# A change to a kernel

A Trainium2 kernel in raw Bass. Each change is traced through the code before it is run; then its result is given, and at the end why.

## The inputs

From the reference program:

~~~python
D_MODEL = 1024
BATCH = 1
SEQ = 512
DEPTH = 2
HEAD_DIM = 64
ROPE_THETA = 10000.0
EPS = 1e-6
NEG_INF = -1e30
Q_BLOCK = 128
MLA_HEADS = 8
MLA_Q_RANK = 256
MLA_KV_RANK = 128
MLA_NOPE_DIM = 64
MLA_ROPE_DIM = 32
MLA_V_DIM = 64
DIL_PATTERNS = ((128, 1), (512, 4), (2048, 16))
DIL_HEADS_PER_GROUP = 4
DIL_HEADS = DIL_HEADS_PER_GROUP * len(DIL_PATTERNS)
BAND_BLOCK = 128
NA_HEADS = 8
NA_KH = 8
NA_KW = 16
GRID_W = 64
N_BRANCH = 3
D_FF = -(-(8 * D_MODEL) // (3 * 256)) * 256
A_COLS = MLA_Q_RANK + MLA_KV_RANK + MLA_ROPE_DIM
B_COLS = 3 * DIL_HEADS * HEAD_DIM
C_COLS = 3 * NA_HEADS * HEAD_DIM
G_COLS = N_BRANCH * D_MODEL
IN_COLS = A_COLS + B_COLS + C_COLS + G_COLS
IN_SPLITS = (MLA_Q_RANK, MLA_Q_RANK + MLA_KV_RANK, A_COLS, A_COLS + B_COLS, A_COLS + B_COLS + C_COLS)
A_OUT = MLA_HEADS * MLA_V_DIM
B_OUT = DIL_HEADS_PER_GROUP * HEAD_DIM
C_OUT = NA_HEADS * HEAD_DIM
ATTN_W = D_MODEL // 2
N_Q_HEADS = ATTN_W // HEAD_DIM
N_KV_HEADS = N_Q_HEADS // 4
def setup_inputs(seed=0):
    out = dict(first_inputs(seed))
    for name, value in second_inputs(seed + 1).items():
        if name != "x":
            out[name + "_2"] = value
    return out
def setup_inputs(seed=0):
    import zlib
    import numpy as np
    out = dict(_drawn_inputs(seed))
    spreads = {}
    factors = {'g_mix': 8.0,
     'g_q': 8.0,
     'g_kv': 8.0,
     'rpb': 4.804,
     'g_ffn': 5.306,
     'g_final': 5.468,
     'b_ada_2': 8.0,
     'q_gain_2': 8.0,
     'k_gain_2': 8.0,
     'ln_b_2': 3.899}
    for name, (base, spread) in spreads.items():
        noise = np.random.default_rng([zlib.crc32(name.encode()), seed]).standard_normal(out[name].shape)
        drawn = base * np.exp(spread * noise) if base else spread * noise
        out[name] = __import__('jax').numpy.asarray(drawn.astype(out[name].dtype))
    for name, factor in factors.items():
        out[name] = (out[name] * factor).astype(out[name].dtype)
    return out
~~~

## The kernel

This version passes the check below. Parts that the changes do not touch are left out, as marked.

~~~python
from contextlib import ExitStack, contextmanager
import numpy as np
import concourse.bass as bass
from concourse import mybir
F32 = mybir.dt.float32
F32R = mybir.dt.float32r
ALU = mybir.AluOpType
ACT = mybir.ActivationFunctionType
AX_X = mybir.AxisListType.X
P = 128
T = 512
D = 1024
DC = D // P
DEPTH = 2
NQB = T // P
HALF_T = T // 2 + 2
HD = 64
# ... lines 18 to 24 left out
Q_RANK, KV_RANK, A_HEADS, NOPE, ROPE = 256, 128, 8, 64, 32
A_SCALE = (NOPE + ROPE) ** -0.5
HD_SCALE = HD ** -0.5
B_HEADS = 4
B_TILES = 3 * B_HEADS * HD // P
# ... lines 30 to 39 left out
A_COLS = Q_RANK + KV_RANK + ROPE
B_COL = A_COLS
C_COL = B_COL + 3 * 12 * HD
# ... lines 43 to 45 left out
B_Q, B_K, B_KREST = 0, 12, (16, 10, 17, 11)
# ... lines 47 to 51 left out
STEPS_1 = (2 + 3 + 2 + 1 + 6 + NQB * B_HEADS + 2 + NQB * C_HEADS + DC
# ... lines 53 to 56 left out
    def next(self, n=1):
        self.k += n
        return self.base + self.k
# ... lines 60 to 64 left out
        before = [(c.base, c.k) for c, _ in counts]
# ... lines 66 to 72 left out
def build(nc, d):
    ctx = ExitStack()
    with ctx:
        place = [-(-nc.sbuf_base // 32) * 32]
        def at(name, shape, offset, dt=F32):
            return nc.alloc_sbuf_tensor_at(name, shape, dt, offset=offset)
# ... lines 79 to 85 left out
        TILE = 4 * T
        x = own("x", [P, DC, T])
        h_at = room(2 * DC * TILE)
        h = at("h", [P, 2 * DC, T], h_at, F32R)
        dft = at("dft", [P, 2, NQB, HALF_T], h_at)
        raw = own("raw", [P, 2, UNIT])
        whi = own("whi", [P, 2, UNIT], F32R)
        wlo = own("wlo", [P, 2, UNIT], F32R)
        scr = room(12 * TILE)
        s32 = at("s32", [P, DC, T], scr)
        c3_hi = at("c3_hi", [P, 3, T], scr, F32R)
        c3 = at("c3", [P, 3, T], scr + 8 * TILE)
        c3_lo = at("c3_lo", [P, 3, T], scr + 8 * TILE, F32R)
        krt = at("krt", [P, T], scr + 11 * TILE)
        bias_c = at("bias_c", [P, 3, C_HEADS, C_WIN], scr)
        sg = at("sg", [P, DC, T], scr)
        ytmp = at("ytmp", [P, T], scr + 8 * TILE)
        cvu = at("cvu", [P, T], scr + 9 * TILE)
        cvy = at("cvy", [P, T], scr + 10 * TILE)
# ... lines 105 to 111 stand in the diff
        va_ = at("va", [P, NQB, A_HEADS * HD], hd + 16 * TILE)
        qc_ = at("qc", [P, C_TILES, T], hd)
        kc_ = at("kc", [P, C_HEADS, T], hd + 4 * TILE)
        vc_ = at("vc", [P, len(C_VSTART), C_HEADS * HD], hd + 12 * TILE)
        mg = at("mg", [P, 2 * DC, T], hd, F32R)
        rsb = at("rsb", [P, T], hd + 19 * TILE)
        lnsq = at("lnsq", [P, DC, T], hd)
        qk2 = at("qk2", [P, 5, T], hd)
        v2 = at("v2", [P, NQB, P], hd + 5 * TILE)
        aux = at("aux", [P, 8, T], hd + 6 * TILE)
        sqt = at("sqt", [P, 5, T], hd + 14 * TILE)
        ac = at("ac", [P, NQB, 2, 2, P], hd + 14 * TILE)
        fou = at("fou", [P, 2, T], hd)
        odd = at("odd", [P, 2, HALF_T], hd + 2 * TILE)
        y_at = room(20 * TILE)
        y = at("y", [P, 20, T], y_at, F32R)
        ada_acc = at("ada_acc", [P, 3, UNIT], y_at + Y_C[0] * TILE)
        places = [y_at + i * TILE for i in range(16, 20)] + [hd + i * TILE for i in (18, 19, 8, 9, 10, 11, 12)]
        q_parts = [at(f"q_parts{i}", [P, T], o, F32R) for i, o in enumerate(places[0:8])]
        k_lead = [at(f"k_lead{i}", [P, T], o, F32R) for i, o in enumerate(places[8:10])]
        prob = own("prob", [P, 2, 768])
        pt = own("pt", [P, 2, 768])
        prob_3 = at("prob_3", [P, 768], scr + 6 * TILE)
# ... lines 135 to 139 left out
        tmp = [pt_flat[:, i * T:(i + 1) * T] for i in range(3)]
        pt_3 = at("pt_3", [P, 768], scr + 3 * TILE)
        slots_b = [pt[:, 0, :], pt[:, 1, :], pt_3[:]]
        slots_a = [*tmp, at("pt_a", [P, T], y_at + 12 * TILE)[:]]
        slots_c = [pt_flat[:, i * C_WIN:(i + 1) * C_WIN] for i in range(3)]
        rope = own("rope", [P, 2, T])
        tab_at = room(2 * TILE)
# ... lines 147 to 176 left out
        out_b, out_c = rdens[:, B_HEADS * HD:], flat[:, 4 * C_WIN:]
        ps = [ctx.enter_context(nc.psum_tensor(f"ps{b}", [P, T], F32)) for b in range(8)]
# ... lines 179 to 186 left out
        bank_free = [sem(f"bank_free{b}") for b in range(2)]
# ... lines 188 to 208 left out
        fin_done = sem("fin_done")
# ... lines 210 to 219 left out
        swapped = [sem(f"swapped{s}") for s in range(2)]
        half_turned = sem("half_turned")
# ... lines 222 to 263 left out
        def b_order(ph, dst, src):
            return dst.rearrange("p f (i r) -> p f i r", r=4)[:, :, :, ph], src
# ... lines 266 to 284 left out
        def _(sp):
# ... lines 286 to 301 left out
            with repeat(sp, DEPTH, [(split_n[0], UNITS_1[0]), (split_n[1], UNITS_1[1]), (rope_n, 3),
                                    (kv_n, KV_GOT), (ada_n[0], 12), (ada_n[1], 12)]) as lay:
                def abc(first, pairs):
                    with repeat(sp, pairs, [(split_n[0], 1), (split_n[1], 1)]) as j:
                        for s in range(2):
                            load(s, d["w_abc"][lay, 2 * j + (first + s)])
# ... lines 308 to 311 left out
                sp.dma_start(rope[:], d["rope_b"]).then_inc(in_rope, 16)
# ... lines 313 to 326 left out
                for s in range(2):
                    load_ada(s, d["w_abc"][lay, 22 + s])
# ... lines 329 to 344 left out
                for part, n in enumerate(FF_PARTS):
# ... lines 346 to 352 left out
            sp.dma_start(rope[:], d["rope_2"]).then_inc(rope_in, 16)
# ... lines 354 to 382 left out
        def _(pool):
# ... lines 384 to 386 left out
            def cut(s, cols=UNIT):
                pool.wait_ge(landed[s], land_n[s].next(16))
                n = done_n[s].next()
                for first, free, made in ((0, half_used[s], half_split[s]), (HALF, unit_done[s], split[s])):
                    r = slice(first, first + cols // 2)
# ... lines 392 to 397 left out
            def ada(parts):
                for third, first, end in parts:
                    acc = ada_acc[:, third, :]
                    if third == 2:
                        pool.wait_ge(s_done, s_n.now() + NQB * B_HEADS)
                    for c in range(first, end):
# ... lines 404 to 408 left out
                        else:
                            pool.tensor_tensor(raw[:, s, :], raw[:, s, :], factor, ALU.mult).then_inc(ada_step, 1)
                            pool.wait_ge(ada_step, step_n.next())
                            pool.tensor_tensor(acc, acc, raw[:, s, :], ALU.add).then_inc(ada_used[s], 1)
            def pair_sums(src, ready, count):
                for c in range(0, DC - 2, 2):
                    pool.wait_ge(ready, count.next(2))
                    pool.tensor_tensor(lnsq[:, c], src[:, c], src[:, c + 1], ALU.add).then_inc(pair_ready, 1)
# ... lines 417 to 422 left out
            with repeat(pool, DEPTH, [(land_n[0], (UNITS_1[0] + 12) * 16), (land_n[1], (UNITS_1[1] + 12) * 16),
                                      (done_n[0], UNITS_1[0]), (done_n[1], UNITS_1[1]),
                                      (hi_n, 2 * sum(UNITS_1)), (step_n, 3 * (DC - 1)), (s_n, 80)]):
                pairs(B_TILES + 1)
                cut(0)
                cut(1, DC * HD)
                pairs(B_TILES // 2)
# ... lines 430 to 443 left out
                for part, n in enumerate(FF_PARTS):
# ... lines 445 to 457 left out
        def _(pe):
# ... lines 459 to 467 left out
            def tiles(bank, s, n, moving, rest, m=P, half=None, each=None, halfway=None):
                out = ps[bank][0:m, :]
                per = n // 2 if half is None else n
                for c in range(n):
                    part, k = (c // per, c % per) if half is None else (half, c)
                    w = slice(part * HALF + k * m, part * HALF + (k + 1) * m)
# ... lines 474 to 485 left out
            def unit(s, n, moving, rest, m=P, each=None, halfway=None, bank=None):
                if bank is None:
                    pe.wait_ge(bank_free[s], free_n[s].next())
# ... lines 489 to 498 left out
            def two_units(n, moving, rest, each, banks):
# ... lines 500 to 502 left out
                for c in range(n):
                    w = slice(c * P, (c + 1) * P)
# ... lines 505 to 518 left out
            def token_sums(chunks, bank=6, col=0, waits=None, first=True, last=True):
                for c, src in enumerate(chunks):
# ... lines 521 to 538 left out
            def attention(n_heads, scores, value, chunks, ring, slots, banks, o_banks, r_bank, o_read=None, between=None,
# ... lines 540 to 572 left out
                def reciprocals(qb):
# ... lines 574 to 576 left out
                    for hh in range(n_heads):
                        half = slice(HD * (hh % 2), HD * (hh % 2) + HD)
# ... lines 579 to 621 left out
            with repeat(pe, DEPTH, [(split_n[0], UNITS_1[0]), (split_n[1], UNITS_1[1]), (free_n[0], 55), (free_n[1], 55),
# ... lines 623 to 633 left out
                pairs(B_TILES - 1, DC, h_hi, h_lo)
# ... lines 635 to 637 left out
                fin_n.next(2 * B_TILES)
                def v_units(pairs_of_v, starts, banks, outputs=None, fill=lambda k: None, bank_read=lambda: None):
                    def turn_v(s):
                        pe.wait_ge(bank_free[s], free_v[s].next())
                        pe.wait_ge(fin_done, fin_n.next() + 1)
                        bank_read()
                        for c, k0 in enumerate(starts):
                            last = nc.tensor.transpose(ps[banks[c // 4]][:, c % 4 * P:(c % 4 + 1) * P],
                                                       tmp[s][:, k0:k0 + P], ident)
                        last.then_inc(post_done, 1)
                    free_v = [Count(), Count()]
                    for s in range(2):
                        free_v[s].base, free_v[s].k = free_n[s].base, free_n[s].k + s
                    with repeat(pe, pairs_of_v - 1, [(split_n[0], 1), (split_n[1], 1), (free_n[0], 1), (free_n[1], 1),
                                                     (free_v[0], 1), (free_v[1], 1), (fin_n, 2)]):
                        if outputs is not None:
                            pe.wait_ge(y_ready, outputs)
                        for s in (1, 0):
                            unit(s, DC, h_hi, h_lo)
                            turn_v(1 - s)
                            fill(1 - s)
                    unit(1, DC, h_hi, h_lo)
                    turn_v(0)
                    fill(2)
                    turn_v(1)
# ... lines 663 to 681 stand in the diff
                unit(0, DC, h_hi, h_lo, halfway=lambda: token_sums(sqa[2:3], bank=7).then_inc(nsum_done, 1))
                pe.wait_ge(fin_done, fin_n.now() + 2)
                pe.wait_ge(b_split, bs_n.next(2))
                pe.wait_ge(rs_ready, rs_n.next())
                spread(rs, AT_C, 6)
                spread(rs, AT_C + NQB, 7).then_inc(rsb_done, 1)
                c_n.next(3)
                def b_v_units(third_score):
                    v_units(B_TILES // 2, [c * P for c in range(NQB)], (7,),
                            fill=lambda k: third_score() if k == 2 else None,
                            bank_read=lambda: pe.wait_ge(c_ready, c_n.now()))
                attention(B_HEADS, b_scores, b_value, 6, ring_b, slots_b, (2, 4), (7,), 1, between=b_v_units, ready=v_read, behind=1)
                pe.wait_ge(c3_split, cs_n.next())
                a_banks = (0, 2, 3, 4, 5, 6, 7, 1)
                def products(out, *pairs_of):
                    for k, (left, right) in enumerate(pairs_of):
                        one_ = nc.tensor.matmul(out, left, right, start=(k == 0), stop=(k == len(pairs_of) - 1))
# ... lines 699 to 701 left out
                def hi_lo(cols, s, c):
                    w = slice(cols, cols + P)
# ... lines 704 to 730 left out
                for c in range(NQB):
# ... lines 732 to 736 left out
                    block_, uv = slice(c * P, (c + 1) * P), slice(HALF, UNIT)
# ... lines 738 to 773 left out
                pe.wait_ge(bank_free[1], free_n[1].now() + 1)
# ... lines 775 to 780 left out
                def c_scores(b, hh, bank):
                    if b == 0 and hh in (4, 6):
                        pe.wait_ge(bank_free[hh // 2 - 2], free_n[hh // 2 - 2].now() + 1)
# ... lines 784 to 813 left out
                for part, n in enumerate(FF_PARTS):
# ... lines 815 to 835 left out
            def mean_of(parts, bank, column=inv_d, between=()):
                for i, (part, sm, count) in enumerate(parts):
# ... lines 838 to 843 left out
            def norm_of_squares(between):
                parts = chunk_sums(lnsq, sq_ready, sq_n)
                for i, (part, sm, count) in enumerate(parts):
# ... lines 847 to 854 left out
            for lay in range(DEPTH):
# ... lines 856 to 873 left out
                def head_sums(t):
                    pe.wait_ge(bank_free[t % 2], free_0[t % 2] + t // 2 + 1)
# ... lines 876 to 888 left out
                pe.wait_ge(bank_free[1], free_0[1] + 3)
# ... lines 890 to 903 left out
                for t in range(5):
# ... lines 905 to 907 left out
                    if t >= 1:
                        pe.wait_ge(qn_ready, qn_n.next())
                        if t >= 3:
                            pe.wait_ge(fin_done, fin_n.now() + t + 1)
# ... lines 912 to 915 left out
                pe.wait_ge(fin_done, fin_n.now() + 6)
# ... lines 917 to 920 left out
                pe.wait_ge(fin_done, fin_n.now() + 2)
# ... lines 922 to 930 left out
                def gates_read():
                    pe.wait_ge(ch_used, chu_n.next(2))
                    for b in range(2):
                        pe.wait_ge(bank_free[b], free_n[b].now() + 1)
                def g_scores(qb, hh, bank):
                    group, block_of_q = hh // 4, slice(qb * P, (qb + 1) * P)
# ... lines 937 to 939 left out
                attention(8, g_scores, full_values(v2, lambda hh: (hh // 4) * HD), NQB, ring_3, tmp, (2, 3, 4), (7, 1), 5,
# ... lines 941 to 956 left out
                others = chunk_by_chunk(y2_done, y2_n, 4)
                y_hi, y_lo = y[:, 0:DC], y[:, DC:2 * DC]
                unit(0, DC, y_hi, y_lo, each=lambda c: (y_ready, y_n.now()) if c < 4 else others(c - 4))
                unit(1, DC, y_hi, y_lo)
                mean_of([(x[:, 0, :], bank_free[0], free_n[0].now() + 1)], 5, inv_p)
                pairs(DC // 2 - 1, DC, y_hi, y_lo)
                pe.wait_ge(sum_ready, sum_n.next())
                nc.tensor.matmul(ps[5][:], inv_d.to_broadcast([P, P]), tmp[2], start=True, stop=False)
                token_sums([tmp[2]], bank=4, last=False)
                pe.wait_ge(sum_ready, sum_n.next())
                token_sums([lnsq[:, 0]], bank=6, last=False)
                pe.wait_ge(bank_free[1], free_n[1].now() + 1)
# ... lines 969 to 977 left out
        def _(act):
# ... lines 979 to 985 left out
            def copy_out(s, dst, src, scale=1.0, func=ACT.Copy, m=P):
                act.wait_ge(unit_done[s], ud_n[s].next())
                nc.scalar.activation(dst, src, func, scale=scale).then_inc(bank_free[s], 1)
# ... lines 989 to 994 left out
            def next_input(gain):
                for c in range(DC):
                    act.wait_ge(bank_free[c % 2], free_n[c % 2].next())
# ... lines 998 to 1034 left out
            for i, sm in enumerate(in_x):
                r = slice(2 * i, 2 * i + 2)
                act.dma_start(x[:, r], d["xT"][:, r]).then_inc(sm, 16)
            act.dma_start(rope[:], d["rope_b"]).then_inc(in_rope, 16)
# ... lines 1039 to 1047 left out
            with repeat(act, DEPTH, [(ud_n[0], UNITS_1[0]), (ud_n[1], UNITS_1[1]), (free_n[0], 55), (free_n[1], 55), (var_n, 3),
                                     (post_n, 10), (fin_n, 22), (proj_n, 8), (c_n, 3), (kv_n, KV_STEPS - 1), (nm_n, 80),
                                     (t_n, 80), (on_n, 12), (r_n, 12), (gl_n, 3 * DC), (m_n, DC), (ff_n, FF_TILES)]):
                def rope_tiles(scale, times):
                    with repeat(act, times, [(ud_n[0], 1), (ud_n[1], 1), (fin_n, 2)]):
                        for s in range(2):
                            act.wait_ge(fin_done, fin_n.next())
                            act.wait_ge(unit_done[s], ud_n[s].next())
                            for half in range(4):
                                to, frm = 32 * half, 32 * (half ^ 1)
                                last = nc.scalar.activation(ps[4 + s][to:to + 32, :], ps[s][frm:frm + 32, :], ACT.Copy,
                                                            scale=scale)
                            last.then_inc(swapped[s], 1)
                def v_copies(times, parts):
                    with repeat(act, times, [(post_n, 2)]) as j:
                        for s in range(2):
# ... lines 1064 to 1066 left out
                                last = nc.scalar.activation(to, ps[bank][:, 0:n * P].rearrange("p (c e) -> p c e", e=P), ACT.Copy)
                            last.then_inc(fin_done, 1)
                    for s in range(2):
                        ud_n[s].next(times)
                    fin_n.next(2 * times)
                def latent(u):
                    act.wait_ge(unit_done[u % 2], ud_n[u % 2].next())
                    nc.scalar.activation(c3[:, u, :], ps[u % 2][:], ACT.Copy)
                    nc.scalar.activation(sqa[u], ps[u % 2][:], ACT.Square).then_inc(bank_free[u % 2], 1)
                latent(0)
                latent(1)
                root(NQB)
                def lead(src, to, halves):
                    for hh in range(B_HEADS):
                        r = slice(HD * (hh % 2), HD * (hh % 2) + HD)
                        for other in range(halves):
                            half = (hh + other) % 2
                            last = nc.scalar.activation(y[HD * half:HD * half + HD, to + hh, :], src[r, hh // 2, :], ACT.Copy)
                    last.then_inc(blead_ready, 1)
                rope_tiles(HD_SCALE, 3)
                lead(qb_, B_Q, 1)
                rope_tiles(1.0, 2)
                lead(kb_, B_K, 2)
                rope_tiles(1.0, 1)
                latent(2)
                ud_n[1].next()
                root(2 * NQB, AT_C)
                def y_block(at, n, order, src):
                    def out(qb, rest):
                        return order(qb, y[:, at[rest]:at[rest] + n, :],
                                     src[qb % len(src)][:, 0:n * P].rearrange("p (f q) -> p f q", q=P))
                    return out
                def latents_and_v():
                    v_copies(3, lambda cols: [(7, vb_[:, :, cols])])
                    for u in range(3):
                        act.wait_ge(c_ready, c_n.next())
                        nc.scalar.activation(c3_hi[:, u, :], c3[:, u, :], ACT.Copy).then_inc(c3hi_ready, 1)
                attention(B_HEADS, 768, lambda i: ring_b[i % 3], True, y_block(Y_B, 2, b_order, [out_b]), ring_b, slots_b, 1,
                          between=latents_and_v)
                for i, bank in ((2, 3), (3, 4), (6, 7), (7, 1)):
                    act.wait_ge(proj_done, proj_n.now() + i + 1)
                    pair = i % 2 + i // 4 * 2
                    nc.scalar.activation(qa_[0:NOPE, 2 * pair, :], ps[bank][0:NOPE, :], ACT.Copy)
                    nc.scalar.activation(qa_[0:NOPE, 2 * pair + 1, :], ps[bank][NOPE:P, :], ACT.Copy).then_inc(nope_got, 1)
# ... lines 1111 to 1128 left out
                with repeat(act, DC // 2, [(ud_n[0], 5), (ud_n[1], 5), (gl_n, 6), (m_n, 2)]) as j:
                    for e in range(2):
# ... lines 1131 to 1136 left out
                        nc.scalar.activation(mg[:, bass.ds(2 * j + e, 1), :].rearrange("p a t -> p (a t)"), tmp[e],
# ... lines 1138 to 1143 left out
                for part, n in enumerate(FF_PARTS):
                    with repeat(act, n, [(ud_n[0], 1), (ud_n[1], 1), (free_n[0], 1), (free_n[1], 1), (ff_n, 1)]) as j:
                        ud_n[0].next()
                        ud_n[1].next()
                        act.wait_ge(bank_free[0], free_n[0].next())
                        nc.scalar.activation(prob[:, 0, 0:T], tmp[1], ACT.Silu).then_inc(silu_ready, 1)
                        free_n[1].next()
                        act.wait_ge(ff_ready, ff_n.next())
                        nc.scalar.activation(y[:, bass.ds(j, 1), :].rearrange("p a t -> p (a t)"), tmp[0],
# ... lines 1153 to 1158 left out
            for lay in range(DEPTH):
# ... lines 1160 to 1171 left out
                for t, bank in enumerate((2, 3, 0, 1, 0)):
                    act.wait_ge(unit_done[t % 2], ud_n[t % 2].next())
                    nc.scalar.activation(qk2[:, t, :], ps[bank][:], ACT.Copy)
                    nc.scalar.activation(sqt[:, t, :], ps[bank][:], ACT.Square).then_inc(bank_free[t % 2], 1)
# ... lines 1176 to 1182 left out
                def lead(t):
                    act.wait_ge(fin_done, fin_n.next() + 2)
                    for g in range(2):
                        r = slice(HD * g, HD * g + HD)
                        if t < 4:
                            last = nc.scalar.activation(q_parts[2 * t + g][r, :], qk2[r, t, :], ACT.Copy)
                        else:
                            for half in range(2):
                                last = nc.scalar.activation(k_lead[g][HD * half:HD * half + HD, :], qk2[r, t, :], ACT.Copy)
                    last.then_inc(qhi_ready, 1)
                fin_n.next()
                for t in range(7):
                    gate(t)
                    if 1 <= t <= 5:
                        lead(t - 1)
# ... lines 1198 to 1206 left out
                attention(8, T, lambda i: ps[2 + i % 3][:], False, g_out, ring_3, tmp, 5, gated=True)
# ... lines 1208 to 1215 left out
                for m in range(DC):
                    act.wait_ge(bank_free[m % 2], free_n[m % 2].next())
# ... lines 1218 to 1226 left out
        def _(dve):
# ... lines 1228 to 1235 left out
            swap_n, turned_n = [Count(), Count()], Count()
# ... lines 1237 to 1241 left out
            def roots(cols, first=0, signal=True):
                r = slice(first, first + cols)
# ... lines 1244 to 1248 left out
                last = nc.vector.scalar_tensor_tensor(out=rs[:, r], in0=nt[:, r], scalar=1.5, in1=rs[:, r],
                                                      op0=ALU.add, op1=ALU.mult)
                last.then_inc(rs_ready, 1) if signal else step(last)
            def variance(bank, cols, first, width, eps):
                return nc.vector.tensor_scalar(var[:, first:first + cols], ps[bank][:, 0:cols], 1.0 / width, eps,
                                               ALU.mult, ALU.add)
# ... lines 1255 to 1267 left out
            def square(c):
                dve.wait_ge(sq_ready, sq_n.next())
                if c > 0:
                    added = nc.vector.tensor_tensor(s32[:, 0, :], s32[:, 0, :], s32[:, c, :], ALU.add)
# ... lines 1272 to 1275 left out
            def add_x(first, m):
                chunk = x[:, bass.ds(m, 1), :].rearrange("p a t -> p (a t)")
                dve.wait_ge(unit_done[first], ud_n[first].next())
                nc.vector.tensor_tensor(chunk, ps[first][:], chunk, ALU.add).then_inc(bank_free[first], 1)
# ... lines 1280 to 1335 left out
            for i, (sm, v) in enumerate([(split[0], 1), (split[1], 1), (unit_done[0], 1), (unit_done[1], 1),
                                         (half_split[0], 1), (half_split[1], 1), (half_used[0], 1), (half_used[1], 1),
                                         (bank_free[0], 1), (bank_free[1], 1), (fin_done, 2), (gl_ready, 3),
# ... lines 1339 to 1348 left out
            with repeat(dve, DEPTH, [(st_n, STEPS_1), (ud_n[0], UNITS_1[0]), (ud_n[1], UNITS_1[1]), (free_n[0], 55), (free_n[1], 55),
                                     (nsum_n, 3), (std_n, 3), (rsb_n, 4), (hhi_n, 2 * DC), (fin_n, 22), (rb_n, 3), (swap_n[0], 6), (swap_n[1], 6), (turned_n, 12), (ir_n, 16),
# ... lines 1351 to 1354 left out
                x_norm(NQB)
                token_scale(7)
                dve.wait_ge(in_rope, ir_n.next(16))
                for i in range(2):
                    step(nc.vector.tensor_tensor(rope[:, i, :], rope[:, i, :], rsb[:], ALU.mult))
                nc.vector.memset(dummy[:, 13:14], 0.0)
                def b_rope(dst, first, times, scale=1.0):
                    with repeat(dve, times, [(free_n[0], 1), (free_n[1], 1), (swap_n[0], 1), (swap_n[1], 1),
                                             (turned_n, 2)]) as j:
                        for s in range(2):
                            dve.wait_ge(swapped[s], swap_n[s].next())
                            nc.vector.scalar_tensor_tensor(out=tmp[s], in0=ps[s][:], scalar=scale, in1=rope[:, 0, :],
                                                           op0=ALU.mult, op1=ALU.mult).then_inc(bank_free[s], 1)
                            nc.vector.tensor_tensor(ps[4 + s][:], ps[4 + s][:], rope[:, 1, :], ALU.mult).then_inc(half_turned, 1)
                            dve.wait_ge(bank_free[s], free_n[s].next())
                            dve.wait_ge(half_turned, turned_n.next())
                            to = dst[:, bass.ds(2 * j + (first + s), 1), :].rearrange("p a (f i) -> p (a i) f", f=4)
# ... lines 1372 to 1377 stand in the diff
                        r = slice(HD * (hh % 2), HD * (hh % 2) + HD)
                        place, half = to(hh)
                        last = nc.vector.tensor_tensor(y[HD * half:HD * half + HD, place, :], src[r, hh // 2, :],
                                                       y[r, lead + hh, :].bitcast(F32), ALU.subtract)
                    last.then_inc(b_split, 1)
                fin_n.next(12)
                free_n[0].next()
# ... lines 1385 to 1396 stand in the diff
                dve.wait_ge(unit_done[1], ud_n[1].next(8))
                nc.vector.tensor_tensor(krt[64:96, :], ps[1][0:32, :], tab_a[0:32, 0, :], ALU.mult)
                nc.vector.tensor_tensor(prob_3[64:96, 0:T], ps[1][32:64, :], tab_a[32:64, 1, :],
                                        ALU.mult).then_inc(bank_free[1], 1)
                free_n[1].next()
                def two(tile, first):
                    return tile[:, first:first + 2 * NQB].rearrange("p (a b) -> p a b", a=2)
                def for_both(tile):
                    return tile[:, 0:NQB].unsqueeze(1).to_broadcast([P, 2, NQB])
                dve.wait_ge(nsum_done, nsum_n.next())
                nc.vector.tensor_scalar(var[:, AT_C:AT_C + NQB], ps[6][:, 0:NQB], 1.0 / Q_RANK, None, ALU.mult)
                nc.vector.tensor_scalar(var[:, AT_C + NQB:AT_C + 2 * NQB], ps[7][:, 0:NQB], 1.0 / KV_RANK, None, ALU.mult)
                step(nc.vector.tensor_tensor(rs2[:], rs[:, 0:NQB], rs[:, 0:NQB], ALU.mult))
                step(nc.vector.tensor_tensor(two(var, AT_C), two(var, AT_C), for_both(rs2), ALU.mult))
                nc.vector.tensor_scalar(var[:, AT_C:AT_C + 2 * NQB], var[:, AT_C:AT_C + 2 * NQB], EPS, None,
                                        ALU.add).then_inc(var_ready, 1)
                roots(2 * NQB, AT_C, signal=False)
                nc.vector.tensor_tensor(two(rs, AT_C), two(rs, AT_C), for_both(rs), ALU.mult).then_inc(rs_ready, 1)
                dve.wait_ge(bank_free[1], free_n[1].now())
                step(nc.vector.tensor_tensor(krt[64:96, :], krt[64:96, :], prob_3[64:96, 0:T], ALU.add))
# ... lines 1417 to 1419 left out
                for i, (g, bank) in enumerate(((16, 6), (17, 6), (18, 7))):
# ... lines 1421 to 1426 left out
                def v_scaled(times, order):
                    with repeat(dve, times, [(ud_n[0], 1), (ud_n[1], 1), (fin_n, 2)]):
                        for s in range(2):
                            dve.wait_ge(fin_done, fin_n.next())
                            dve.wait_ge(unit_done[s], ud_n[s].next())
                            to, frm = order(tmp[s], ps[s][:])
                            _, by = order(tmp[s], rsb[:])
                            nc.vector.tensor_tensor(to, frm, by, ALU.mult).then_inc(bank_free[s], 1)
# ... lines 1435 to 1439 left out
                def b_max(ph, hh, i):
                    m0 = (3 - ph) * P
                    masked = ring_b[i % 3]
                    nc.vector.tensor_tensor(masked[:, 0:T], ps[2 + 2 * (i % 2)][:], mask_b[:, m0:m0 + T], ALU.add)
                    step(nc.vector.tensor_tensor(masked[:, T:768], ps[3 + 2 * (i % 2)][:, 0:2 * P],
                                                 mask_b[:, 7 * P:9 * P], ALU.add))
# ... lines 1446 to 1451 left out
                attention(B_HEADS, 768, b_max, False, y_block(Y_B, 2, b_order, [out_b]), ring_b, slots_b, (7,), [out_b], 1,
# ... lines 1453 to 1456 left out
                for four, banks in enumerate(((0, 2), (5, 6))):
                    dve.wait_ge(proj_done, proj_n.now() + 4 * four + 2)
                    straight, turned = ps[banks[0]], tmp[four]
                    nc.vector.tensor_tensor(turned, ps[banks[1]][:], tab_a[:, 1, :], ALU.mult)
                    step(nc.vector.tensor_tensor(straight[:], straight[:], tab_a[:, 0, :], ALU.mult))
                    for e in range(4):
                        r = slice(32 * e, 32 * e + 32)
                        last = nc.vector.tensor_tensor(qa_[64:96, 4 * four + e, :], straight[r, :], turned[r, :], ALU.add)
# ... lines 1465 to 1479 left out
                nc.vector.tensor_tensor(mod_all[:, bass.ds(lay, 1), :], ps[3][:, 0:ADA_UNITS].unsqueeze(1),
                                        v2_all[:, bass.ds(lay, 1), 0:ADA_UNITS], ALU.add).then_inc(mod_got, 1)
                dve.wait_ge(bias_in, bias_n.next(16))
                def c_queries(first):
                    for t in range(2):
# ... lines 1485 to 1487 left out
                        nc.vector.scalar_tensor_tensor(out=to, in0=frm, scalar=HD_SCALE, in1=by, op0=ALU.mult,
                                                       op1=ALU.mult).then_inc(bank_free[t], 1)
                def c_keys(first):
                    for t in range(2):
                        dve.wait_ge(unit_done[t], ud_n[t].next())
                        for half in range(2):
                            r = slice(HD * half, HD * half + HD)
# ... lines 1495 to 1497 left out
                        last.then_inc(bank_free[t], 1)
                def c_max(b, hh, i):
                    step(nc.vector.tensor_tensor(ring_c[i % 4], ps[2 + i % 4][:, 0:C_WIN], bias_c[:, C_BIAS[b], hh, :], ALU.add))
# ... lines 1501 to 1511 left out
                with repeat(dve, DC // 2, [(ud_n[0], 5), (ud_n[1], 5), (sig_n, 6), (pr_n, 6), (mhi_n, 2), (st_n, 2)]) as j:
                    for e in range(2):
# ... lines 1514 to 1516 left out
                        t1, t2 = tmp[e], tmp[2]
# ... lines 1518 to 1524 left out
                        step(nc.vector.tensor_tensor(t1, t1, t2, ALU.add))
# ... lines 1526 to 1528 left out
                        nc.vector.tensor_tensor(t1, t1, t2, ALU.add).then_inc(m_ready, 1)
# ... lines 1530 to 1550 left out
                def feed_forward(j, banks):
                    dve.wait_ge(unit_done[0], ud_n[0].next())
                    nc.vector.tensor_tensor(tmp[1], ps[banks[0]][:], rsb[:], ALU.mult).then_inc(bank_free[0], 1)
                    dve.wait_ge(unit_done[1], ud_n[1].next())
                    nc.vector.tensor_tensor(tmp[2], ps[banks[1]][:], rsb[:], ALU.mult).then_inc(bank_free[1], 1)
# ... lines 1556 to 1559 left out
                    dve.wait_ge(bank_free[1], free_n[1].next())
                    nc.vector.tensor_tensor(tmp[0], tmp[2], prob[:, 0, 0:T], ALU.mult).then_inc(ff_ready, 1)
                    dve.wait_ge(mhi_ready, mhi_n.next())
                    nc.vector.tensor_tensor(y[:, bass.ds(j + 8, 1), :].rearrange("p a t -> p (a t)"), tmp[0],
                                            y[:, bass.ds(j, 1), :].rearrange("p a t -> p (a t)").bitcast(F32),
                                            ALU.subtract).then_inc(mg_ready, 1)
                for part, n in enumerate(FF_PARTS):
# ... lines 1567 to 1577 left out
            nc.vector.tensor_scalar(scales, scales, 1.0, None, ALU.add).then_inc(mod_ready, 1)
            mean_n = Count()
            for lay in range(DEPTH):
                vec, mod = v2_all[:, lay, :], mod_all[:, lay, :]
                first, second = slice(0, NQB), slice(NQB, 2 * NQB)
# ... lines 1583 to 1588 left out
                for k in range(DC):
                    if lay == 0 and k == 3:
                        dve.wait_ge(nsum_done, nsum_n.next())
                        nc.vector.tensor_scalar(var[:, second], ps[6][:, first], 1.0 / D, EPS, ALU.mult,
                                                ALU.add).then_inc(var_ready, 1)
# ... lines 1594 to 1598 left out
                if lay == 0:
                    step(nc.vector.scalar_tensor_tensor(out=var[:, first], in0=ps[4][:, first], scalar=1.0 / D,
                                                        in1=rs2[:], op0=ALU.mult, op1=ALU.mult))
                    nc.vector.tensor_scalar(var[:, first], var[:, first], LN_EPS, None, ALU.add).then_inc(var_ready, 1)
                    roots(NQB, signal=False)
                    nc.vector.tensor_tensor(rs[:, first], rs[:, first], rs[:, second], ALU.mult).then_inc(rs_ready, 1)
                else:
                    nc.vector.tensor_scalar(var[:, first], ps[4][:, first], 1.0 / D, LN_EPS, ALU.mult,
                                            ALU.add).then_inc(var_ready, 1)
                    roots(NQB)
                dve.wait_ge(rsb_done, rsb_n.next())
                for c in range(DC + 2):
# ... lines 1611 to 1613 left out
                    if c >= 2:
                        dve.wait_ge(hhi_ready, hhi_n.next())
                        nc.vector.scalar_tensor_tensor(out=h[:, DC + c - 2, :], in0=s32[:, c - 2, :],
                                                       scalar=mod[:, c - 2:c - 1], in1=h[:, c - 2, :].bitcast(F32),
                                                       op0=ALU.add, op1=ALU.subtract).then_inc(h_ready, 1)
# ... lines 1619 to 1630 left out
                nc.vector.tensor_copy(v2[:], ps[7][:].rearrange("p (c e) -> p c e", e=P)).then_inc(fin_done, 1)
                def q_rest(t):
                    dve.wait_ge(qhi_ready, qhi_n.next())
                    for g in range(2):
                        r, other = slice(HD * g, HD * g + HD), slice(HD * (1 - g), HD * (1 - g) + HD)
# ... lines 1636 to 1643 left out
                def convolution(t):
# ... lines 1645 to 1648 left out
                    step(nc.vector.scalar_tensor_tensor(out=out[:, 1:T], in0=cvu[:, 0:T - 1], scalar=w[0],
                                                        in1=out[:, 1:T], op0=ALU.mult, op1=ALU.add))
                    step(nc.vector.scalar_tensor_tensor(out=out[:, 0:T - 1], in0=cvu[:, 1:T], scalar=w[2],
                                                        in1=out[:, 0:T - 1], op0=ALU.mult, op1=ALU.add))
                    step(nc.vector.tensor_tensor(out, out, aux[:, 6 + t, :], ALU.mult))
                for t in range(6):
                    if t == 2:
                        for s in range(2):
                            dve.wait_ge(bank_free[s], free_n[s].now() + 7)
# ... lines 1658 to 1664 left out
                    if t >= 1:
                        dve.wait_ge(post_done, post_n.next())
                        tile = qk2[:, t - 1, :]
                        nc.vector.tensor_tensor(tmp[t % 2], ps[4 + (t - 1) % 2][:], rope[:, 1, :], ALU.mult)
                        step(nc.vector.tensor_tensor(tile, tile, rope[:, 0, :], ALU.mult))
                        nc.vector.tensor_tensor(tile, tile, tmp[t % 2], ALU.add).then_inc(fin_done, 1)
# ... lines 1671 to 1677 left out
                for t in range(2):
                    dve.wait_ge(bank_free[t], free_n[t].now() + 10)
# ... lines 1680 to 1694 left out
                attention(8, T, lambda qb, hh, i: ps[2 + i % 3][:], True, g_out, ring_3, tmp, (7, 1), [out_g[:]], 5, gated=True,
                          between=channel_parts, aside=conv_rest)
                for t in range(2):
                    dve.wait_ge(odd_ready, odd_n.next())
                    mid = T // 2
                    nc.vector.tensor_tensor(fou[:, t, 0:mid + 1], ps[2 + t][:, 0:mid + 1], odd[:, t, 0:mid + 1], ALU.add)
# ... lines 1701 to 1711 left out
                for m in range(DC):
                    if m == 0:
                        step(nc.vector.tensor_scalar(tmp[0], x[:, 0, :], ALPHA, None, ALU.mult))
                    else:
                        if m == 1:
                            dve.wait_ge(mean_done, mean_n.next())
                        step(nc.vector.scalar_tensor_tensor(out=tmp[m % 2], in0=x[:, m, :], scalar=ALPHA, in1=ps[5][:],
                                                            op0=ALU.mult, op1=ALU.subtract))
                    if m >= 2:
                        added = nc.vector.tensor_tensor(tmp[2], x[:, 0, :] if m == 2 else tmp[2], x[:, m - 1, :], ALU.add)
                        added.then_inc(sum_ready, 1) if m == DC - 1 else step(added)
                        dve.wait_ge(sq_ready, sq_0 + m)
                        added = nc.vector.tensor_tensor(lnsq[:, 0, :], lnsq[:, 0, :], lnsq[:, m - 1, :], ALU.add)
                        added.then_inc(sum_ready, 1) if m == DC - 1 else step(added)
                    dve.wait_ge(unit_done[m % 2], ud_n[m % 2].next())
                    resid = nc.vector.scalar_tensor_tensor(out=x[:, m, :], in0=ps[m % 2][:], scalar=mod[:, 16 + m:17 + m],
                                                           in1=tmp[m % 2], op0=ALU.mult, op1=ALU.add)
                    resid.then_inc(bank_free[m % 2], 1)
# ... lines 1730 to 1738 left out
                step(nc.vector.tensor_scalar(var[:, first], ps[6][:, first], 1.0 / D, LN_EPS, ALU.mult, ALU.add))
# ... lines 1740 to 1751 left out
def tables():
# ... lines 1753 to 1759 left out
    rope_b = np.stack([np.tile(np.concatenate([c, c]), (2, 1)), np.tile(np.concatenate([-s, s]), (2, 1))], 1)
    c, s = angles(ROPE)
    cc, ss = np.concatenate([c, c]), np.concatenate([-s, s])
# ... lines 1763 to 1769 left out
    rope_2 = np.stack([np.tile(np.concatenate([c for c, _ in parts for _ in range(2)]), (2, 1)),
                       np.tile(np.concatenate([q for _, s in parts for q in (-s, s)]), (2, 1))], 1)
# ... lines 1772 to 1777 left out
    mask_b = np.where(np.concatenate(mask, 1), f(0), f(NEG))
# ... lines 1779 to 1782 left out
        first = np.clip(qc - 8, 0, GRID - 16)
# ... lines 1784 to 1792 left out
    cst = np.concatenate([np.eye(P, dtype=f), perm16, tail], 1)
# ... lines 1794 to 1797 left out
    chdft = np.concatenate([np.kron(np.eye(2), np.cos(a)), np.kron(np.eye(2), np.sin(a))], 1) * norm
    out = dict(rope_b=rope_b, rope_2=rope_2, tab_a=tab_a, mask_b=mask_b, cst=cst,
               dft=dft, chdft=chdft)
    return {k: np.ascontiguousarray(v, dtype=f) for k, v in out.items()}, np.stack(index)
def kernel(**inputs):
    import concourse.bacc as bacc
    from concourse.bass_utils import run_bass_kernel_spmd
    a = {k: np.asarray(v) for k, v in inputs.items()}
    consts, bias_index = tables()
    def units(w, cols):
        n = w.shape[1] // P
        return np.stack([w[:, :, c].reshape(DEPTH, n, P, len(c)).transpose(0, 2, 1, 3).reshape(DEPTH, P, n * len(c))
                         for c in cols], 1)
    def blocks(first, n, width=P):
        return [np.arange(first + width * i, first + width * (i + 1)) for i in range(n)]
    def column(v):
        v = v.reshape(*v.shape[:-1], -1, P)
        return np.moveaxis(v, -1, 0)
    w_in = a["w_in"]
    kr = Q_RANK + KV_RANK + np.arange(ROPE)
    kr_unit = units(w_in, [np.concatenate([kr, np.roll(kr, ROPE // 2)])])
# ... lines 1819 to 1825 stand in the diff
    uq_units = []
    for four in (uq[:4], uq[4:]):
        turn = four[:, NOPE:]
        uq_units += [[turn.ravel(), np.roll(turn, ROPE // 2, 1).ravel(), four[:2, :NOPE].ravel(), four[2:, :NOPE].ravel()]]
    w_uq = np.stack([np.stack([a["w_uq"][:, :, c].reshape(DEPTH, 2, P, P).transpose(0, 2, 1, 3) for c in u], 2)
                     .reshape(DEPTH, P, UNIT) for u in uq_units], 1)
    ukv = np.arange(A_HEADS * 2 * HD).reshape(A_HEADS, 2, HD)
    w_ukv = a["w_ukv"][:, :, np.concatenate([ukv[:, 0].ravel(), ukv[:, 1].ravel()])]
    rpb = a["rpb"].reshape(DEPTH, C_HEADS, -1)
    rpb = np.pad(rpb, [(0, 0), (0, 0), (0, 1)], constant_values=NEG)
    w2 = a["w2"]
    head_pairs = np.concatenate([np.r_[HD * i:HD * i + HD, HD * (i + 4):HD * (i + 4) + HD] for i in range(4)])
    in2 = [head_pairs[P * i:P * i + P] for i in range(4)] + blocks(512, 2)
    in2 += blocks(2304, 2) + blocks(1280, 2) + blocks(1792, 2) + blocks(1536, 2)
    in2 += blocks(768, 4) + blocks(2048, 2) + blocks(2560, 2)
    fmix = np.zeros((DEPTH, P, 2, P), np.float32)
    for g in range(4):
        r = slice(HD * (g % 2), HD * (g % 2) + HD)
# ... lines 1844 to 1846 left out
    arrays = dict(
        consts,
        xT=np.ascontiguousarray(a["x"][0].T).reshape(DC, P, T).transpose(1, 0, 2),
        w_abc=w_abc, w_gate=np.stack(gates, 2),
        w_a=np.concatenate([w_uq, w_ukv[:, None]], 1),
        w_pac=np.concatenate([units(a["w_pa"], blocks(0, DC)), units(a["w_pc"], blocks(0, DC))], -1),
        w_pb=units(a["w_pb"], blocks(0, DC)), w_o=units(a["w_o"], blocks(0, DC)),
        w13=np.stack([units(a["w1"], blocks(0, FF_TILES)), units(a["w3"], blocks(0, FF_TILES))], 2),
        w2_0=units(w2[:, :8 * P], blocks(0, DC)), w2_1=units(w2[:, 8 * P:16 * P], blocks(0, DC)),
        w2_2=units(w2[:, 16 * P:], blocks(0, DC)),
        bias_c=rpb[:, :, bias_index].transpose(0, 3, 2, 1, 4),
        v1=np.concatenate([np.concatenate([column(a[k]) for k in ("g_mix", "g_ffn", "g_q", "g_kv")], -1),
                           np.tile(column(a["g_final"])[:, None], (1, 1, 3))[:, :, 0:N_V1]], 1),
        gfin=column(a["g_final"]), cvec=column(a["c_2"][0]),
        v2=np.concatenate([column(a[k]) for k in ("b_ada_2", "ln_g_2", "ln_b_2")] + two + [conv], -1),
        w_ada=a["w_ada_2"].reshape(DEPTH, DC, P, 3, D).transpose(0, 3, 1, 2, 4).reshape(DEPTH, ADA_UNITS, P, D), w_in2=units(a["w_in_2"], in2),
        w_out=units(a["w_out_2"], blocks(0, DC)), fmix=fmix)
# ... lines 1864 to 1870 left out
~~~

## The check

Each version is built for the chip and then run in the instruction-level simulator with its race detector on. The run must end, and the outputs must be finite and agree with the reference within bounds. A version can fail by a data race, a semaphore race, a deadlock, NaN or inf, wrong values, a read of memory that it has not written, or a refusal by the build. The simulator fills memory that was never written with NaN and refuses most reads of bytes that still belong to an earlier tile.

## Change 1, to the kernel above

~~~diff
--- before.py
+++ after.py
@@ -105,7 +105,8 @@
         out_g = at("out_g", [P, T], scr + 11 * TILE)
         hd = room(20 * TILE)
         qb_ = at("qb", [P, B_TILES, T], hd)
-        kb_ = at("kb", [P, B_TILES, T], hd + 6 * TILE)
+        kb_ = at("kb", [P, 2, T], hd + 6 * TILE)
+        kz = [at(f"kz{hh}", [P, NQB, 2, P], hd + o * TILE) for hh, o in enumerate((8, 10, 0, 6))]
         vb_ = at("vb", [P, NQB, 12 * HD], hd + 12 * TILE)
         qa_ = at("qa", [P, A_HEADS, T], hd)
         ka_ = at("ka", [P, A_HEADS, T], hd + 8 * TILE)
@@ -663,19 +664,11 @@
                 def v_read():
                     pe.wait_ge(fin_done, fin_n.now() + 2)
                 def b_scores(ph, hh, bank):
-                    for g in range(3):
-                        hg = g * B_HEADS + hh
-                        r = slice(HD * (hg % 2), HD * (hg % 2) + HD)
-                        q = qb_[r, hg // 2, ph * P:(ph + 1) * P]
-                        if g == 0:
-                            q_rows = slice(ph * P, (ph + 1) * P)
-                            nc.tensor.matmul(ps[bank][:], y[:, B_Q + hh, q_rows], y[:, B_K + hh, :], start=True, stop=False)
-                            nc.tensor.matmul(ps[bank][:], y[:, B_Q + hh, q_rows], y[:, B_KREST[hh], :],
-                                             start=False, stop=True)
-                        else:
-                            last = nc.tensor.matmul(ps[bank + 1][:, (g - 1) * P:g * P], q,
-                                                    kb_[r, hg // 2, ph * P:(ph + 1) * P], start=True, stop=True)
-                    return last
+                    q_rows = slice(ph * P, (ph + 1) * P)
+                    nc.tensor.matmul(ps[bank][:], y[:, B_Q + hh, q_rows], y[:, B_K + hh, :], start=True, stop=False)
+                    nc.tensor.matmul(ps[bank][:], y[:, B_Q + hh, q_rows], y[:, B_KREST[hh], :], start=False, stop=True)
+                    return nc.tensor.matmul(ps[bank + 1][:, 0:2 * P], qb_[:, 2 + hh, q_rows],
+                                            kz[hh][:, ph].rearrange("p g i -> p (g i)"), start=True, stop=True)
                 def b_value(ph, hh, c):
                     g, chunk = (0, c) if c < 4 else (c - 3, ph)
                     return vb_[:, chunk, (g * B_HEADS + hh) * HD:(g * B_HEADS + hh + 1) * HD]
@@ -1372,6 +1365,20 @@
                             nc.vector.tensor_tensor(to, ps[4 + s][:].rearrange("p (i f) -> p i f", f=4),
                                                     tmp[s].rearrange("p (i f) -> p i f", f=4),
                                                     ALU.add).then_inc(fin_done, 1)
+                def b_keys_apart(hh):
+                    s = hh % 2
+                    dve.wait_ge(swapped[s], swap_n[s].next())
+                    nc.vector.tensor_tensor(tmp[s], ps[s][:], rope[:, 0, :], ALU.mult).then_inc(bank_free[s], 1)
+                    nc.vector.tensor_tensor(ps[4 + s][:], ps[4 + s][:], rope[:, 1, :], ALU.mult).then_inc(half_turned, 1)
+                    dve.wait_ge(bank_free[s], free_n[s].next())
+                    dve.wait_ge(half_turned, turned_n.next())
+                    for g in range(2):
+                        rows, others = slice(HD * g, HD * g + HD), slice(HD * (1 - g), HD * (1 - g) + HD)
+                        nc.vector.memset(kz[hh][others, :, g, :], 0.0)
+                        last = nc.vector.tensor_tensor(kz[hh][rows, :, g, :].rearrange("p f i -> p i f"),
+                                                       ps[4 + s][rows, :].rearrange("p (i f) -> p i f", f=4),
+                                                       tmp[s][rows, :].rearrange("p (i f) -> p i f", f=4), ALU.add)
+                    last.then_inc(fin_done, 1)
                 def b_rest(src, lead, to):
                     dve.wait_ge(blead_ready, bl_n.next())
                     for hh in range(B_HEADS):
@@ -1385,12 +1392,15 @@
                 free_n[1].next()
                 b_rope(qb_, 0, 3, HD_SCALE)
                 b_rest(qb_, B_Q, lambda hh: (B_Q + hh, 1 - hh % 2))
-                b_rope(kb_, 0, 2)
+                b_rope(kb_, 0, 1)
+                for hh in range(2):
+                    b_keys_apart(hh)
                 for hh in range(B_HEADS):
                     zero = HD * (1 - hh % 2)
                     nc.vector.memset(y[zero:zero + HD, B_KREST[hh], :].bitcast(F32), 0.0)
                 b_rest(kb_, B_K, lambda hh: (B_KREST[hh], hh % 2))
-                b_rope(kb_, 4, 1)
+                for hh in range(2, B_HEADS):
+                    b_keys_apart(hh)
                 ud_n[0].next(8)
                 free_n[0].next()
                 dve.wait_ge(in_tab, 16 * N_TAB)
@@ -1819,7 +1829,11 @@
     kr_unit = kr_unit.reshape(DEPTH, 1, P, 2, -1)
     kr_unit = np.pad(kr_unit, [(0, 0)] * 4 + [(0, HALF - kr_unit.shape[-1])]).reshape(DEPTH, 1, P, UNIT)
     c_units = blocks(C_COL, 3 * C_TILES)
-    w_abc = np.concatenate([units(w_in, blocks(0, 2) + blocks(B_COL, 2 * B_TILES) + blocks(2 * P, 1)), kr_unit,
+    b_units = []
+    for first in (B_COL, B_COL + 12 * HD):
+        head = blocks(first, 12, HD)
+        b_units += blocks(first, 2) + [np.concatenate([head[4 + hh], head[8 + hh]]) for hh in range(B_HEADS)]
+    w_abc = np.concatenate([units(w_in, blocks(0, 2) + b_units + blocks(2 * P, 1)), kr_unit,
                             units(w_in, blocks(B_COL + 2 * B_TILES * P, B_TILES) + [c_units[i] for i in (8, 9, 10, 11, 0, 1, 4, 5, 2, 3, 6, 7)])], 1)
     gates = [units(w_in, blocks(G_COL + D * g, DC)) for g in (0, 2, 1)]
     uq = np.arange(A_HEADS * (NOPE + ROPE)).reshape(A_HEADS, NOPE + ROPE)
~~~

### Trace

**Step 1. Inventory.**
- Hunk 1: `kb_` shrinks to two tiles at `hd + 6 * TILE`. New F32 tensors `kz[0..3]`, shape [128, 4, 2, 128], sit at hd offsets 8, 10, 0 and 6 tiles.
- Hunk 2 (PE): `b_scores` replaces four 64-row matmuls by two on `y`, and one of K=128, N=256 into `ps[bank + 1][:, 0:2 * P]`.
- Hunk 3 (VectorE): new `b_keys_apart(hh)`, using `ps[s]`, `ps[4 + s]`, `tmp[s]`, `swapped`, `bank_free`, `half_turned`, `fin_done`.
- Hunk 4 (VectorE): six K tiles become one `b_rope` pair, two `b_keys_apart`, the rest pass, then two more.
- Hunk 5 (host): `w_abc` columns for B queries and keys are permuted.

**Step 2. Space and aliases.** TILE is 512·4 = 2048 bytes. One `kz` holds 4·2·128 = 1024 floats = 4096 bytes = two tiles. So `kz[0]` covers hd tiles 8–9, `kz[1]` 10–11, `kz[2]` 0–1 and `kz[3]` 6–7. `vb` starts at 12, so nothing grows. Two overlaps are new: `kz[2]` lies on `qb_` tiles 0–1, and `kz[3]` lies on both tiles of `kb_`. Those need an order.

**Step 3. Host columns.** Does the layout match the device? `head = blocks(first, 12, HD)` gives twelve 64-wide ranges. `blocks(first, 2)` keeps heads 0–3 in tiles 0–1; tile 2+hh is head 4+hh in rows 0–63 and head 8+hh in rows 64–127. That is 6 units for Q from `B_COL` and 6 for K from `B_COL + 12 * HD`, 12 in all as `2 * B_TILES` was, each 128 columns wide. The V units still start at `B_COL + 2 * B_TILES * P`. The unit sequence and counts that SP, Pool and PE walk are the same. The rope table is tiled per 64 rows and ScalarE swaps 32-row halves inside each 64, so the regrouping is transparent to it.

**Step 4. Arithmetic of the score.** The old g=1 product for hh used head 4+hh into columns 0–127, and g=2 used head 8+hh into 128–255. Now lhsT is `qb_[:, 2 + hh, q_rows]`, with hh=0 reading tile 2 and hh=3 tile 5. The rhs `kz[hh][:, ph]` is 256 contiguous floats: columns 0–127 hold group 1 in rows 0–63 with zeros below, and columns 128–255 hold group 2 in rows 64–127 with zeros above. The K=128 sum therefore adds exact zeros to the wanted 64 terms. The bank and columns read by `b_max` (`ps[3 + ...][:, 0:2 * P]`) are those written. Both operands are F32, the output is 256 of 512 columns of one bank, and it is one group with `start=True`. Legal and equal in value.

**Step 5. Order of tokens inside kz.** `b_rope` writes token 4i+f to position 128f+i. In `b_keys_apart`, `kz[hh][rows, :, g, :]` viewed "p f i -> p i f" is fed by `ps[4 + s][rows, :]` viewed "p (i f) -> p i f", so token 4i+f lands at [f, g, i]. With ph=2, i=5 the query column is token 22 and the key column 5 is token 22 as well. Consistent.

**Step 6. Are all bytes of kz written?** For g=0, rows 0–63 of slot 0 get keys and rows 64–127 of slot 0 get `memset` zero; for g=1 the roles swap. All 128 rows, 4 blocks and both slots are covered, for every hh and in each layer, so stale `qb_` or `kb_` values cannot survive in a zero quarter. The VectorE operands are one PSUM input and one SBUF input on equal start rows, so neither the two-PSUM-input rule of the Trainium skill's PSUM page nor the two-quadrant rule of its VectorE page is touched.

**Step 7. Semaphore counts.** Per layer on VectorE: `b_rope(qb_, 0, 3)` advances each `swap_n[s]` by 3 and `turned_n` by 6. `b_rope(kb_, 0, 1)` adds 1 and 2. Four `b_keys_apart` with s = 0, 1, 0, 1 add 2 to each `swap_n` and 4 to `turned_n`. Totals are 6, 6 and 12, equal to the declared `(swap_n[0], 6)`, `(swap_n[1], 6)`, `(turned_n, 12)`. `bank_free[s]` and `fin_done` each get one increment per tile, as before; `fin_n.next(12)` still fits. `free_n[s].next()` is taken after the increment on the same `tmp[s]` writer, so the read of `tmp[s]` is waited for, and `half_turned` covers `ps[4 + s]`.

**Step 8. Can ScalarE outrun or stall?** Its code is unchanged. Tile n waits `fin_done` ≥ n+1 with 2 pre-counted, so it needs tile n−2. Tile 10 needs tile 8, i.e. `b_keys_apart(0)`, before it rewrites `ps[4]`; `last.then_inc(fin_done, 1)` follows both reads of that bank. `lead(kb_, ...)` runs after tile 9's wait for 10, so tiles 6 and 7 are finished and `kb_` is complete. It uses `hh // 2` of 0 and 1, inside the shrunk tensor. VectorE waits for that lead only after tile 9, which ScalarE feeds before the lead. No cycle.

**Step 9. Is kz[2] written while qb_ tiles 0–1 are needed?** ScalarE's `lead(qb_, B_Q, 1)` reads them, and VectorE's `b_rest(qb_, ...)` waits `blead_ready` first. `b_keys_apart(2)` is later on VectorE, so ScalarE's reads are over. VectorE's own reads precede in a queue that the skill calls strict FIFO, and with several waits in between. PE's new `b_scores` reads only tiles 2–5 of `qb_`; group 0 goes through `y`.

**Step 10. Is kz[3] written while kb_ is needed?** `b_rest(kb_, ...)` waits for the second `blead_ready`, which ends ScalarE's reads, then performs its own. `b_keys_apart(2)` comes next with its `swapped`, `bank_free` and `half_turned` waits, and only then `b_keys_apart(3)`. The reads precede the overwrite.

**Step 11. Does PE read kz after the last write?** Before attention it does `pe.wait_ge(fin_done, fin_n.now() + 2)` with 12 counted, so 14, the two initial plus twelve tiles. Each tile's increment sits on its last VectorE instruction, behind the memsets and the first half on the same in-order queue. All four `kz` are covered.

**Step 12. The longer lifetime.** hd tiles 0–1 and 6–7 used to be dead during scoring; now PE reads them until the last B score. Does anyone write there early? `qa_` (tiles 0–15) is written by ScalarE after `proj_done` of later PE products and by VectorE after `proj_done`; matmuls complete in program order, so those come after every B score. `vb_` is at 12–17, `rsb` at 19, and `c3`, `krt` in scr. The place of `sqa`, written by `latent(2)` in this interval, and the left-out allocations are not printed.

**Step 13. Earlier lifetime.** `kz[0]` and `kz[1]` reach tiles 9–11 one or two tiles sooner than `kb_` did. The printed earlier tenants, `mg` and `lnsq`, belong to work finished before the B projections. No conflict visible.

**Step 14. Weighing.** No fault was followed to a failure. The riskiest new access is `kz[3]` over `kb_`, closed by `dve.wait_ge(blead_ready, bl_n.next())` in `b_rest` ahead of it; second is the extended life of hd tiles 0–1 and 6–7, closed for `qa_` by the `proj_done` waits. What remains is an unseen tenant of those tiles. The forecast is a pass.

Verdict before the run: it passes the check (chance of passing: 86 in 100).

### Result

The version passed the check. It also gave the right result on a Trainium2 chip.

## Why change 1 passed

A near version failed with a data race:

~~~text
RaceCondition: Single-core race (core 0)
READ(kb_67) without proper synchronization with prior op WRITE(kb_67) which is DVE instruction #68, but this READ is only synchronized with DVE instructions through #61.
Prior Instruction I-10342 : DVE TensorTensor wait:S[half_turned]>=R[DVE_tmp_10339] out=[dt.float32@kb_67_set:[[1024, 128], [1, 128], [128, 4]]] in=[dt.float32@ps4_set:[[512, 128], [1, 512]], dt.float32@pt_102_set:[[1536, 128], [1, 512]]] op=AluOpType.add  update:S[fin_done]++1
Current Instruction I-8645 : ACT Activation out=[dt.float32r@y_89_set+6144:[[10240, 64], [1, 512]]] in=[dt.float32@kb_67_set:[[1024, 64], [1, 512]], 0, 1, 0] func=ActivationFunctionType.Copy 
~~~

From that version to this one:

~~~diff
--- before.py
+++ after.py
@@ -1079,7 +1079,7 @@
                 rope_tiles(HD_SCALE, 3)
                 lead(qb_, B_Q, 1)
+                rope_tiles(1.0, 2)
+                lead(kb_, B_K, 2)
                 rope_tiles(1.0, 1)
-                lead(kb_, B_K, 2)
-                rope_tiles(1.0, 2)
                 latent(2)
                 ud_n[1].next()
@@ -1394,9 +1394,11 @@
                 b_rest(qb_, B_Q, lambda hh: (B_Q + hh, 1 - hh % 2))
                 b_rope(kb_, 0, 1)
+                for hh in range(2):
+                    b_keys_apart(hh)
                 for hh in range(B_HEADS):
                     zero = HD * (1 - hh % 2)
                     nc.vector.memset(y[zero:zero + HD, B_KREST[hh], :].bitcast(F32), 0.0)
                 b_rest(kb_, B_K, lambda hh: (B_KREST[hh], hh % 2))
-                for hh in range(B_HEADS):
+                for hh in range(2, B_HEADS):
                     b_keys_apart(hh)
                 ud_n[0].next(8)
~~~

The easiest break is ScalarE copying `kb_` before VectorE has finished it. In ScalarE's unchanged code, `rope_tiles(1.0, 2)` stands before `lead(kb_, B_K, 2)`. Counting the Q tiles as 0–5, tile n waits for `fin_done` ≥ n+1, and two increments are given at the start. Tile 9 therefore waits for 10, which means tiles 0–7 are finished, and tiles 6 and 7 are all of the shrunk `kb_`.

The near version ran `rope_tiles(1.0, 1)` and then the lead. Its last wait was tile 7's, for 8, which covers tiles 0–5 only. The message shows exactly this: I-8645 reads `kb_67` tile 0 into `y` at +6144 = 12·512, which is `B_K`. It was ordered only through DVE #61, while the `TensorTensor` write was #68. The rule that a read needs a synchronised write comes from the message; the counts come from the code.

VectorE matches: `b_rope(kb_, 0, 1)`, two `b_keys_apart`, `b_rest`, then the other two. `b_rest` waits for `blead_ready` before `kz[3]` overwrites `kb_`, and before `kz[2]` overwrites `qb_` tiles 0–1, whose lead was awaited earlier. PE reads `kz` only after `fin_done` reaches `fin_n.now() + 2`, all twelve tiles.

The trace in hindsight. The forecast was right. Step 8 decided it: tile 9's wait for 10 finishes tiles 6 and 7 before the lead, which is the order the near version lacked.

Step 1 is false in "replaces four 64-row matmuls": the old `b_scores` had two matmuls on `y`, which stay, and two 64-row ones. Step 12 is false in "`qa_` (tiles 0–15)": `[P, A_HEADS, T]` is 8 tiles, 0–7, and `ka_` takes 8–15. Step 13 is false in counting `lnsq` among the tenants of tiles 9–11: `[P, DC, T]` at `hd` is tiles 0–7, while `ka_` of the layer before, on tiles 8–15, is a printed tenant that it does not name. None of these touches the conclusion.

Steps 12 and 13 rested partly on left-out lines (`sqa`, unseen tenants, when earlier tenants end). The simulator run showed no race there, and the chip run gave the right result.

To carry over. When a tensor filled tile by tile is shortened or regrouped, recount, for each reader on another engine, which tile its last wait really covers, because a wait that runs two tiles behind covers the last tiles only if later tiles are waited for first.
